# A change to a kernel

A Trainium2 kernel in Tile. Each change is traced through the code before it is run; then its result is given, and at the end why.

## The inputs

From the reference program:

~~~python
D_MODEL = 1024
BATCH = 1
SEQ = 1024
DEPTH = 1
GRID_W = 64
CTX_LEN = 256
D_POOL = 1024
POOL_GROUPS = 4
POOL_WINDOWS = (2, 4, 8, 16)
POOL_GW = D_POOL // POOL_GROUPS
D_LRU = 1024
LRU_BLOCKS = 8
LRU_BW = D_LRU // LRU_BLOCKS
LRU_CONV_W = 4
LRU_C = 8.0
D_FF = 3 * D_MODEL
FFN_CONV_W = 3
N_MOD = 6
EPS = 1e-6
D_IN = D_POOL + 2 * D_LRU + 2 * D_MODEL
SPLITS = (D_POOL, D_POOL + D_LRU, D_POOL + 2 * D_LRU, D_POOL + 2 * D_LRU + D_MODEL)
kernel_name = 'hybrid_pool_rglru_convffn_dit_block'
_drawn_inputs = setup_inputs
def setup_inputs(seed: int = 0) -> dict:
    key = jax.random.key(seed)
    ks = jax.random.split(key, 32)
    f32 = jnp.float32
    def nrm(k, shape, scale):
        return jax.random.normal(k, shape, f32) * scale
    p_lam = jax.random.uniform(ks[19], (DEPTH, 2, D_LRU), f32, 0.9, 0.999)
    return {
        'x': nrm(ks[0], (BATCH, SEQ, D_MODEL), 1.0),
        'c': nrm(ks[1], (BATCH, D_MODEL), 1.0),
        'ctx': nrm(ks[2], (BATCH, CTX_LEN, D_MODEL), 1.0),
        'c_ctx': nrm(ks[3], (D_MODEL,), 1.0),
        'w_mod': nrm(ks[4], (DEPTH, D_MODEL, N_MOD * D_MODEL), D_MODEL ** -0.5),
        'b_mod': nrm(ks[5], (DEPTH, N_MOD * D_MODEL), 0.01),
        'g_pre_mix': 1.0 + nrm(ks[6], (DEPTH, D_MODEL), 0.05),
        'g_post_mix': 1.0 + nrm(ks[7], (DEPTH, D_MODEL), 0.05),
        'g_pre_ffn': 1.0 + nrm(ks[8], (DEPTH, D_MODEL), 0.05),
        'g_post_ffn': 1.0 + nrm(ks[9], (DEPTH, D_MODEL), 0.05),
        'w_in': nrm(ks[10], (DEPTH, D_MODEL, D_IN), D_MODEL ** -0.5),
        'pool_w': nrm(ks[11], (DEPTH, POOL_GROUPS, POOL_GW, POOL_GW), POOL_GW ** -0.5),
        'pool_scale': 1.0 + nrm(ks[12], (DEPTH, D_POOL), 0.1),
        'lru_conv_w': nrm(ks[13], (DEPTH, LRU_CONV_W, D_LRU), LRU_CONV_W ** -0.5),
        'lru_conv_b': nrm(ks[14], (DEPTH, D_LRU), 0.01),
        'lru_wa': nrm(ks[15], (DEPTH, 2, LRU_BLOCKS, LRU_BW, LRU_BW), LRU_BW ** -0.5),
        'lru_ba': nrm(ks[16], (DEPTH, 2, D_LRU), 0.01),
        'lru_wx': nrm(ks[17], (DEPTH, 2, LRU_BLOCKS, LRU_BW, LRU_BW), LRU_BW ** -0.5),
        'lru_bx': nrm(ks[18], (DEPTH, 2, D_LRU), 0.01),
        'lru_lambda': jnp.log(p_lam) - jnp.log1p(-p_lam),
        'w_proj_pool': nrm(ks[20], (DEPTH, D_POOL, D_MODEL), D_POOL ** -0.5),
        'w_proj_lru': nrm(ks[21], (DEPTH, D_LRU, D_MODEL), D_LRU ** -0.5),
        'w_out': nrm(ks[22], (DEPTH, D_MODEL, D_MODEL), D_MODEL ** -0.5),
        'w_up': nrm(ks[23], (DEPTH, D_MODEL, 2 * D_FF), D_MODEL ** -0.5),
        'ffn_conv_w': nrm(ks[24], (DEPTH, FFN_CONV_W, FFN_CONV_W, 1, D_FF), 1.0 / FFN_CONV_W),
        'ffn_conv_b': nrm(ks[25], (DEPTH, D_FF), 0.01),
        'w_down': nrm(ks[26], (DEPTH, D_FF, D_MODEL), D_FF ** -0.5),
    }
def setup_inputs(seed=0):
    import zlib
    import numpy as np
    out = dict(_drawn_inputs(seed))
    spreads = {}
    factors = {'ctx': 22.851,
     'b_mod': 3.164,
     'lru_conv_b': 6.088,
     'lru_ba': 64.0,
     'lru_bx': 39.628,
     'ffn_conv_b': 8.0}
    for name, (base, spread) in spreads.items():
        noise = np.random.default_rng([zlib.crc32(name.encode()), seed]).standard_normal(out[name].shape)
        drawn = base * np.exp(spread * noise) if base else spread * noise
        out[name] = __import__('jax').numpy.asarray(drawn.astype(out[name].dtype))
    for name, factor in factors.items():
        out[name] = (out[name] * factor).astype(out[name].dtype)
    return out
~~~

## The kernel

This version passes the check below.

~~~python
from contextlib import ExitStack
import concourse.bass as bass
import concourse.tile as tile
from concourse import mybir
from concourse.masks import make_identity
from concourse._compat import with_exitstack
F32 = mybir.dt.float32
F32R = mybir.dt.float32r
AF = mybir.ActivationFunctionType
ALU = mybir.AluOpType
PSUM = bass.MemoryType.PSUM
D = 1024
SEQ = 1024
CTX = 256
P = 128
KT = 8
ROWS = 16
COLS = 64
NF = 24
NB = 8
WINDOWS = (2, 4, 8, 16)
EPS = 1e-6
SX = SEQ + CTX
_VEC_PARTS = [
    ("b_mod", 16), ("g_pre_mix", 8), ("pool_scale", 8), ("lru_conv_w", 32), ("lru_conv_b", 8),
    ("lru_ba", 16), ("lru_bx", 16), ("lam", 16), ("ffn_conv_w", 216), ("ffn_conv_b", 24), ("cc", 16),
]
VOFF = {}
_o = 0
for _n, _w in _VEC_PARTS:
    VOFF[_n] = _o
    _o += _w
NV = _o
@with_exitstack
def block_kernel(ctx: ExitStack, tc: tile.TileContext, x, cx, vecs, rowv, icnt, w_mod1, w_mod, w_in, pool_w,
                 lru_w, w_pp, w_pl, w_out, w_up, w_down, out):
    nc = tc.nc
    V, A, G, T = nc.vector, nc.scalar, nc.gpsimd, nc.tensor
    cpool = ctx.enter_context(tc.tile_pool(name="cpool", bufs=1))
    gpool = ctx.enter_context(tc.tile_pool(name="gpool", bufs=1))
    small = ctx.enter_context(tc.tile_pool(name="small", bufs=1))
    H = lambda name: gpool.tile([P, 2, KT, 2, 512], F32R, name=name, tag="H")
    vec = cpool.tile([P, NV], F32, name="vec")
    nc.sync.dma_start(vec, vecs)
    def vcol(name, i, n=1):
        return vec[:, VOFF[name] + i:VOFF[name] + i + n]
    ident = cpool.tile([P, P], F32, name="ident")
    make_identity(nc, ident)
    yl_d = tc.dram_tile([KT, P, 2, SEQ], F32, name="yl_d")
    yp_d = tc.dram_tile([KT, P, 2, SEQ], F32, name="yp_d")
    sg_d = tc.dram_tile([KT, P, 2, SEQ], F32, name="sg_d")
    gl_d = tc.dram_tile([KT, P, SEQ], F32, name="gl_d")
    m_d = tc.dram_tile([KT, P, 2, SEQ], F32, name="m_d")
    x1_d = tc.dram_tile([SEQ, D], F32, name="x1_d")
    row_d = tc.dram_tile([4, D], F32, name="row_d")
    nm = [0]
    def uid(s):
        nm[0] += 1
        return f"{s}{nm[0]}"
    def f32(ap):
        return ap.bitcast(F32)
    def split(hi, lo, src):
        A.copy(hi, src)
        V.tensor_sub(lo, src, f32(hi))
    def load_w(src, n=1024, tag="whl", bufs=3, pool=None, raw=None):
        if raw is None:
            raw = gpool.tile([P, n], F32, name=uid("raw"), tag="raw", bufs=3)
        nc.sync.dma_start(raw, src)
        w = (pool or gpool).tile([P, 2, n], F32R, name=uid("whl"), tag=tag, bufs=bufs)
        split(w[:, 0, :], w[:, 1, :], raw)
        return w
    def rstd_of(ss, n):
        nb = 3 if n == 1 else 1
        ms = small.tile([P, n], F32, name=uid("ms"), tag=f"ms{n}", bufs=nb)
        V.tensor_scalar(ms, ss, 1.0 / D, EPS, op0=ALU.mult, op1=ALU.add)
        y = small.tile([P, n], F32, name=uid("rs"), tag=f"rs{n}", bufs=nb)
        A.activation(y, ms, AF.Sqrt)
        V.reciprocal(y, y)
        q = small.tile([P, n], F32, name=uid("q"), tag=f"q{n}", bufs=nb)
        V.tensor_mul(q, y, y)
        V.tensor_mul(q, q, ms)
        V.tensor_scalar(q, q, -0.5, 1.5, op0=ALU.mult, op1=ALU.add)
        V.tensor_mul(y, y, q)
        return y
    cs = cpool.tile([P, KT, 2], F32, name="cs")
    ccv = vcol("cc", 0, 16).rearrange("p (k s) -> p k s", s=2)
    S1 = cpool.tile([P, KT, 2], F32, name="S1")
    B1 = cpool.tile([P, KT, 2], F32, name="B1")
    n4 = cpool.tile([P, 16], F32, name="n4")
    p4 = cpool.tile([P, 16], F32, name="p4")
    n8 = cpool.tile([P, 16], F32, name="n8")
    hba = vcol("lru_ba", 0, 32)
    def normed_rows(src, tok_tile, dst, junk, pt_tile, n_tok):
        tiles = []
        ss = small.tile([P, n_tok], F32, name=uid("ss"), tag=f"ss{n_tok}")
        for j in range(n_tok):
            xs = tok_tile()
            nc.sync.dma_start(xs, src[j * P:(j + 1) * P, :])
            A.activation(junk(), xs.rearrange("p (a b) -> p a b", b=512), AF.Square, accum_out=ss[:, j:j + 1])
            tiles.append(xs)
        r = rstd_of(ss, n_tok)
        for j, xs in enumerate(tiles):
            V.tensor_scalar(xs, xs, r[:, j:j + 1], None, op0=ALU.mult)
            for a in range(2):
                pt = pt_tile()
                for k in range(4):
                    T.transpose(pt[:, k, :], xs[:, (4 * a + k) * P:(4 * a + k + 1) * P], ident)
                cp = A.copy if a == 0 else V.tensor_copy
                cp(dst[:, 4 * a:4 * a + 4, j * P:(j + 1) * P], pt)
    def modulate(dst_hi, dst_lo, src, k, which):
        A.activation(dst_hi, src, AF.Identity, scale=S1[:, k, which:which + 1], bias=B1[:, k, which:which + 1])
        G.tensor_scalar(src, src, S1[:, k, which:which + 1], B1[:, k, which:which + 1],
                        op0=ALU.mult, op1=ALU.add)
        V.tensor_sub(dst_lo, src, f32(dst_hi))
    hx = H("hx")
    zctx = tc.tile_pool(name="zc", bufs=1, reuse_waits="tile")
    zc = zctx.__enter__()
    hc = [zc.tile([P, KT, CTX], F32R, name=f"hc{i}", tag=f"hc{i}") for i in range(2)]
    p1ctx = tc.tile_pool(name="z1p", bufs=3, space=PSUM, reuse_waits="tile")
    pp = p1ctx.__enter__()
    pt_tile = lambda: pp.tile([P, 4, P], F32, name=uid("pt"), tag="py", bufs=2)
    with tc.tile_pool(name="z0", bufs=1, reuse_waits="tile") as zp:
        sg = small.tile([P, 16], F32, name="sgc", tag="t16")
        A.activation(sg, vcol("cc", 0, 16), AF.Sigmoid)
        V.tensor_mul(cs, ccv, sg.rearrange("p (k s) -> p k s", s=2))
        csr = zp.tile([P, 2, KT, 2], F32R, name="csr", tag="csr")
        split(csr[:, 0], csr[:, 1], cs)
        xT = [zp.tile([P, KT, 512], F32, name=f"xT{h}", tag=f"xT{h}") for h in range(2)]
        w4 = lambda: zp.tile([P, 1024], F32, name=uid("w4"), tag="w4", bufs=7)
        junk = lambda: hx[:, 1, 0:2, 0, :]
        bm = vcol("b_mod", 0, 16)
        pre = []
        def mod_block(j):
            mt = pp.tile([P, 512], F32, name=uid("mt"), tag="py", bufs=2)
            for a in range(2):
                wm = w4()
                nc.sync.dma_start(wm, w_mod1[j, a])
                wmr = zp.tile([P, 2, 1024], F32R, name=uid("wmr"), tag="wmr", bufs=3)
                split(wmr[:, 0, :], wmr[:, 1, :], wm)
                for kk in range(4):
                    for i, (ci, wi) in enumerate(((0, 0), (0, 1), (1, 0))):
                        T.matmul(mt[0:2, 0:256], csr[:, ci, 4 * a + kk, :], wmr[:, wi, kk * 256:(kk + 1) * 256],
                                 start=(a == 0 and kk == 0 and i == 0), stop=(a == 1 and kk == 3 and i == 2))
            msb = zp.tile([2, 256], F32, name=uid("msb"), tag="msb", bufs=2)
            V.tensor_copy(msb, mt[0:2, 0:256])
            for a in range(2):
                T.transpose(mt[:, 256 + 2 * a:258 + 2 * a], msb[:, a * P:(a + 1) * P], ident[0:2, 0:2])
            V.tensor_scalar(B1[:, j, :], mt[:, 256:258], bm[:, j:j + 1], None, op0=ALU.add)
            V.tensor_scalar(S1[:, j, :], mt[:, 258:260], bm[:, 8 + j:9 + j], 1.0, op0=ALU.add, op1=ALU.add)
            V.tensor_scalar(S1[:, j, :], S1[:, j, :], vcol("g_pre_mix", j), None, op0=ALU.mult)
        def mod_x(h, k):
            modulate(hx[:, h, k, 0, :], hx[:, h, k, 1, :], xT[h][:, k, :], k, 0)
        X0, XJ, WJ = 2, 7, 2
        for j in range(KT):
            if j == X0:
                normed_rows(x[0:512, :], w4, xT[0], junk, pt_tile, 4)
                for k in range(j):
                    mod_x(0, k)
            if j == XJ:
                normed_rows(x[512:1024, :], w4, xT[1], junk, pt_tile, 4)
                for k in range(j):
                    mod_x(1, k)
            mod_block(j)
            if j >= X0:
                mod_x(0, j)
            if j >= XJ:
                mod_x(1, j)
            if j == WJ:
                pre = [load_w(w_in[u]) for u in (6, 7, 22)]
    def unit_mm(ps, w, act, n_act=2, extra=None, half_outer=False):
        wv = w.rearrange("p h (k c) -> p h k c", c=P)
        mm = None
        if half_outer:
            for h in range(n_act):
                for k in range(KT):
                    for i, (wi, ai) in enumerate(((0, 0), (0, 1), (1, 0))):
                        mm = T.matmul(ps[:, h * 512:(h + 1) * 512], wv[:, wi, k, :], act(h, k, ai),
                                      start=(k == 0 and i == 0), stop=(k == KT - 1 and i == 2))
            return mm
        for k in range(KT):
            for i, (wi, ai) in enumerate(((0, 0), (0, 1), (1, 0))):
                st, sp = (k == 0 and i == 0), (k == KT - 1 and i == 2)
                for h in range(n_act):
                    mm = T.matmul(ps[:, h * 512:(h + 1) * 512], wv[:, wi, k, :], act(h, k, ai), start=st, stop=sp)
                if extra is not None:
                    mm = T.matmul(extra[0], wv[:, wi, k, :], extra[1](k, ai), start=st, stop=sp)
        return mm
    hx_act = lambda h, k, i: hx[:, h, k, i, :]
    ones = cpool.tile([P, P], F32, name="ones")
    G.memset(ones, 1.0)
    def mod_steps(zp, pp, rng, nbuf):
        def row(i):
            t = gpool.tile([1, D], F32, name=uid("rowb"), tag="raw", bufs=3)
            nc.sync.dma_start(t, rowv[i:i + 1, :])
            return t
        for j in rng:
            acc = zp.tile([P, D], F32, name=uid("acc"), tag="acc", bufs=1)
            for k in range(KT):
                raw = gpool.tile([P, D], F32, name=uid("rawm"), tag="raw", bufs=3)
                nc.sync.dma_start(raw, w_mod[k * P:(k + 1) * P, j * D:(j + 1) * D])
                if k == 0:
                    V.tensor_scalar(acc, raw, cs[:, k, 0:1], None, op0=ALU.mult)
                else:
                    V.scalar_tensor_tensor(acc, raw, cs[:, k, 0:1], acc, op0=ALU.mult, op1=ALU.add)
                yield
            ps = pp.tile([P, SEQ], F32, name=uid("pm"), tag="pu", bufs=nbuf)
            for h in range(2):
                T.matmul(ps[:, h * 512:(h + 1) * 512], ones, acc[:, h * 512:(h + 1) * 512],
                         start=True, stop=True)
            o = acc[0:1, :]
            V.tensor_add(o, ps[0:1, :], row(j))
            if j == 0:
                V.tensor_mul(o, o, row(4))
            elif j == 2:
                V.scalar_tensor_tensor(o, o, 1.0, row(5), op0=ALU.add, op1=ALU.mult)
            elif j == 3:
                V.tensor_mul(o, o, row(6))
            G.dma_start(row_d[j:j + 1, :], o)
            yield
    def some(gen, n):
        for _ in range(n):
            next(gen, None)
    with tc.tile_pool(name="z1", bufs=1, reuse_waits="tile") as zp:
        n_unit = [0]
        mods = mod_steps(zp, pp, (0, 1), 3)
        wload = lambda u: pre.pop(0) if pre else load_w(w_in[u])
        def gate_unit(which, c):
            w = wload(24 + 8 * which + c)
            ps = pp.tile([P, SEQ], F32, name=uid("pg"), tag="pu")
            mm = unit_mm(ps, w, hx_act)
            s = zp.tile([P, SEQ], F32, name=uid("sg"), tag="sg", bufs=2)
            A.activation(s, ps, AF.Tanh, scale=0.5)
            G.dma_start(sg_d[c, :, which, :], s)
            return mm
        ds, pws, invs = {}, {}, {}
        def pool_unit(c):
            g = c // 2
            w = WINDOWS[g]
            wt = wload(c)
            ps = pp.tile([P, SEQ], F32, name=uid("pu"), tag="pu")
            n_unit[0] += 1
            mm = unit_mm(ps, wt, hx_act, half_outer=n_unit[0] <= NHO)
            pr = w // 2
            nr = ROWS + w - 1
            up = zp.tile([P, nr, COLS], F32, name=uid("up"), tag="up", bufs=2)
            G.memset(up[:, 0:pr, :], 0.0)
            if nr > pr + ROWS:
                G.memset(up[:, pr + ROWS:nr, :], 0.0)
            A.copy(up[:, pr:pr + ROWS, :], ps.rearrange("p (r w) -> p r w", w=COLS))
            if c % 2 == 0:
                inv = zp.tile([P, SEQ], F32, name=uid("inv"), tag="inv")
                nc.sync.dma_start(inv, icnt[g:g + 1, :].to_broadcast([P, SEQ]))
                praw = zp.tile([P, 512], F32, name=uid("praw"), tag="praw")
                nc.sync.dma_start(praw, pool_w[g])
                pw = zp.tile([P, 2, 512], F32R, name=uid("pw"), tag="pw", bufs=1)
                split(pw[:, 0, :], pw[:, 1, :], praw)
                pws[g] = pw.rearrange("p h (o k c) -> p h o k c", o=2, k=2)
                invs[g] = inv
            inv = invs[g]
            ncl = COLS + w - 1
            q = zp.tile([P, ROWS, ncl], F32, name=uid("q"), tag="q", bufs=2)
            G.memset(q[:, :, 0:pr], 0.0)
            if ncl > pr + COLS:
                G.memset(q[:, :, pr + COLS:ncl], 0.0)
            xa = zp.tile([P, 2048], F32, name=uid("xa"), tag="xa", bufs=2)
            cur, n, step = up, nr, 1
            while step < w:
                n -= step
                if 2 * step == w:
                    dst = q[:, :, pr:pr + COLS]
                else:
                    dst = xa[:, 0:n * COLS].rearrange("p (r w) -> p r w", w=COLS)
                V.tensor_add(dst, cur[:, 0:n, :], cur[:, step:step + n, :])
                cur, step = dst, 2 * step
            n, step = ncl, 1
            xv = xa[:, 0:SEQ].rearrange("p (r w) -> p r w", w=COLS)
            while step < w:
                n -= step
                dst = xv if 2 * step == w else q[:, :, 0:n]
                V.tensor_add(dst, q[:, :, 0:n], q[:, :, step:step + n])
                step *= 2
            V.tensor_mul(xa[:, 0:SEQ], xa[:, 0:SEQ], inv)
            V.tensor_sub(xv, xv, up[:, pr:pr + ROWS, :])
            d = zp.tile([P, 2, SEQ], F32R, name=uid("d"), tag="d", bufs=2)
            split(d[:, 0, :], d[:, 1, :], xa[:, 0:SEQ])
            ds[c] = d
            return mm
        def ug_unit(c):
            wu = wload(16 + c)
            pu = pp.tile([P, SEQ], F32, name=uid("pu"), tag="pu")
            n_unit[0] += 1
            mm = unit_mm(pu, wu, hx_act, half_outer=n_unit[0] <= NHO)
            gl = zp.tile([P, SEQ], F32, name=uid("gl"), tag="sg", bufs=2)
            A.activation(gl, pu, AF.Gelu_apprx_tanh)
            G.dma_start(gl_d[c], gl)
            return mm
        def pool_out(g, after):
            pw = pws.pop(g)
            for o in range(2):
                c = 2 * g + o
                yp = zp.tile([P, 2, SEQ], F32R, name=uid("yp"), tag="yp", bufs=1)
                for h in range(2):
                    hs = slice(h * 512, (h + 1) * 512)
                    ps = pp.tile([P, 512], F32, name=uid("pw"), tag="py", bufs=2)
                    with tc.issue_after(after.ins):
                        for k in range(2):
                            for i, (wi, ai) in enumerate(((0, 0), (0, 1), (1, 0))):
                                T.matmul(ps, pw[:, wi, o, k, :], ds[2 * g + k][:, ai, hs],
                                         start=(k == 0 and i == 0), stop=(k == 1 and i == 2))
                    A.activation(yp[:, 0, hs], ps, AF.Copy, scale=vcol("pool_scale", c))
                    V.scalar_tensor_tensor(yp[:, 1, hs], ps, vcol("pool_scale", c), f32(yp[:, 0, hs]),
                                           op0=ALU.mult, op1=ALU.subtract)
                G.dma_start(yp_d[c], f32(yp))
        def ctx_norm():
            xcT = zp.tile([P, KT, CTX], F32, name="xcT", tag="xa", bufs=2)
            normed_rows(cx, lambda: zp.tile([P, D], F32, name=uid("xs"), tag="sg", bufs=2), xcT,
                        lambda: pp.tile([P, 2, 512], F32, name=uid("jk"), tag="pu"), pt_tile, 2)
            for k in range(KT):
                modulate(hc[0][:, k, :], hc[1][:, k, :], xcT[:, k, :], k, 1)
        NHO = 2
        SEQN = "p6 p7 u6 g6 u7 g7 p4 o3 p5 u4 c m u5 m p2 o2 p3 u2 m u3 m p0 o1 p1 u0 m u1 m o0".split()
        mm = None
        for s_ in SEQN:
            kind, n = s_[0], int(s_[1:] or 0)
            if kind == "p":
                mm = pool_unit(n)
            elif kind == "u":
                mm = ug_unit(n)
            elif kind == "g":
                mm = gate_unit(0, n)
            elif kind == "o":
                pool_out(n, mm)
            elif kind == "c":
                ctx_norm()
            else:
                some(mods, 3)
    lam = vcol("lam", 0, 16)
    tt = lambda s: small.tile([P, 16], F32, name=uid(s), tag=s, bufs=1)
    e = tt("sp_e")
    V.tensor_scalar(e, lam, -1.0, None, op0=ALU.mult)
    V.tensor_tensor(e, e, lam, op=ALU.min)
    A.activation(e, e, AF.Exp)
    u1 = tt("sp_u")
    V.tensor_scalar(u1, e, 1.0, None, op0=ALU.add)
    l1 = tt("sp_l")
    A.activation(l1, u1, AF.Ln)
    V.tensor_scalar(u1, u1, -1.0, None, op0=ALU.add)
    eq = tt("sp_q")
    V.tensor_scalar(eq, u1, 0.0, None, op0=ALU.is_equal)
    V.tensor_add(u1, u1, eq)
    V.reciprocal(u1, u1)
    V.tensor_mul(l1, l1, u1)
    V.tensor_add(l1, l1, eq)
    V.tensor_mul(l1, l1, e)
    V.tensor_scalar(u1, lam, -1.0, 0.0, op0=ALU.mult, op1=ALU.max)
    V.tensor_add(l1, l1, u1)
    V.tensor_scalar(p4, l1, 4.0, None, op0=ALU.mult)
    V.tensor_scalar(n4, l1, -4.0, None, op0=ALU.mult)
    V.tensor_scalar(n8, l1, -8.0, None, op0=ALU.mult)
    V.tensor_scalar(hba, hba, 0.5, None, op0=ALU.mult)
    p1ctx.__exit__(None, None, None)
    with tc.tile_pool(name="z2", bufs=1, reuse_waits="tile") as zp, \
            tc.tile_pool(name="z2p", bufs=1, space=PSUM, reuse_waits="tile") as pp:
        hc_act = lambda k, i: hc[i][:, k, :]
        def gate_unit(which, c):
            w = load_w(w_in[24 + 8 * which + c])
            ps = pp.tile([P, SEQ], F32, name=uid("pg"), tag="pu", bufs=2)
            unit_mm(ps, w, hx_act)
            s = zp.tile([P, SEQ], F32, name=uid("sg"), tag="sg", bufs=2)
            A.activation(s, ps, AF.Tanh, scale=0.5)
            G.dma_start(sg_d[c, :, which, :], s)
        LC = SEQ
        def lru_in(c):
            xp = zp.tile([P, 2, SX], F32R, name=uid("xp"), tag="xp", bufs=1)
            xc = zp.tile([P, SX], F32, name=uid("xc"), tag="xc", bufs=2)
            wt = load_w(w_in[8 + c])
            wg = load_w(lru_w[c], 512, tag="wg", bufs=1, pool=zp).rearrange("p h (m c) -> p h m c", c=P)
            ps = pp.tile([P, SEQ], F32, name=uid("pu"), tag="pu", bufs=2)
            pc = pp.tile([P, CTX], F32, name=uid("pc"), tag="pcu")
            unit_mm(ps, wt, hx_act, extra=(pc, hc_act))
            cw = lambda j: vcol("lru_conv_w", j * 8 + c)
            for o, n, p in ((0, SEQ, ps), (LC, CTX, pc)):
                A.activation(xc[:, o:o + n], p, AF.Identity, scale=cw(2), bias=vcol("lru_conv_b", c))
                for j, s in ((0, 2), (1, 1)):
                    V.scalar_tensor_tensor(xc[:, o + s:o + n], p[:, 0:n - s], cw(j), xc[:, o + s:o + n],
                                           op0=ALU.mult, op1=ALU.add)
                V.scalar_tensor_tensor(xc[:, o:o + n - 1], p[:, 1:n], cw(3), xc[:, o:o + n - 1],
                                       op0=ALU.mult, op1=ALU.add)
            split(xp[:, 0, :], xp[:, 1, :], xc)
            return xp, xc, wg
        def lru_scan(c, xp, xc, wg):
            th2 = zp.tile([P, 2, SX], F32, name=uid("th"), tag="th", bufs=1)
            rs, is_ = [], []
            for d in range(2):
                for m, boff, tag in ((d, 0, "r"), (2 + d, 16, "i")):
                    alt = c == KT - 1 and m != d
                    pg = pp.tile([P, SEQ], F32, name=uid("pg"), tag="pu" if alt else "pg", bufs=2 if alt else 1)
                    pgc = pp.tile([P, CTX], F32, name=uid("pc"), tag="pcu" if alt else "pc")
                    for i, (wi, ai) in enumerate(((0, 0), (0, 1), (1, 0))):
                        for h in range(2):
                            T.matmul(pg[:, h * 512:(h + 1) * 512], wg[:, wi, m, :],
                                     xp[:, ai, h * 512:(h + 1) * 512], start=(i == 0), stop=(i == 2))
                        T.matmul(pgc, wg[:, wi, m, :], xp[:, ai, LC:SX], start=(i == 0), stop=(i == 2))
                    t = zp.tile([P, SX], F32, name=uid(tag), tag=tag, bufs=3 if tag == "i" else 2)
                    bc = hba[:, boff + d * 8 + c:boff + d * 8 + c + 1]
                    A.activation(t[:, 0:SEQ], pg, AF.Tanh, scale=0.5, bias=bc)
                    A.activation(t[:, LC:SX], pgc, AF.Tanh, scale=0.5, bias=bc)
                    (rs if tag == "r" else is_).append(t)
                r, i_ = rs[d], is_[d]
                cv = lambda t: t[:, d * 8 + c:d * 8 + c + 1]
                V.scalar_tensor_tensor(i_, i_, 1.0, xc, op0=ALU.add, op1=ALU.mult)
                th = th2[:, d, :]
                A.activation(th, r, AF.Tanh, scale=cv(p4), bias=cv(p4))
                A.activation(r, r, AF.Exp, scale=cv(n4), bias=cv(n4))
                a2 = zp.tile([P, SX], F32, name=uid("a2"), tag="a2", bufs=1)
                G.tensor_mul(a2, r, r)
                V.scalar_tensor_tensor(th, a2, 1.0, th, op0=ALU.add, op1=ALU.mult)
            A.activation(th2, th2, AF.Sqrt, scale=0.25)
            for d in range(2):
                r, i_, th = rs[d], is_[d], th2[:, d, :]
                V.tensor_mul(th, th, i_)
                if d == 0:
                    V.tensor_tensor_scan(i_[:, LC:SX], r[:, LC:SX], th[:, LC:SX], 0.0, op0=ALU.mult, op1=ALU.add)
                    V.tensor_tensor_scan(i_[:, 0:SEQ], r[:, 0:SEQ], th[:, 0:SEQ], i_[:, SX - 1:SX],
                                         op0=ALU.mult, op1=ALU.add)
                else:
                    rv = lambda t, a, b: t[:, a:b][:, ::-1]
                    V.tensor_tensor_scan(rv(i_, LC, SX), rv(r, LC, SX), rv(th, LC, SX), 0.0,
                                         op0=ALU.mult, op1=ALU.add)
                    V.tensor_tensor_scan(rv(i_, 0, SEQ), rv(r, 0, SEQ), rv(th, 0, SEQ), i_[:, LC:LC + 1],
                                         op0=ALU.mult, op1=ALU.add)
            gl = zp.tile([P, SEQ], F32, name=uid("gl"), tag="gl", bufs=1)
            nc.sync.dma_start(gl, gl_d[c])
            y = is_[0][:, 0:SEQ]
            V.tensor_add(y, y, is_[1][:, 0:SEQ])
            V.tensor_mul(y, y, gl)
            yl = zp.tile([P, 2, SEQ], F32R, name=uid("yl"), tag="ylp")
            split(yl[:, 0, :], yl[:, 1, :], y)
            G.dma_start(yl_d[c], f32(yl))
        gq = [(0, c) for c in range(6)] + [(1, c) for c in range(KT)]
        mods = mod_steps(zp, pp, (2, 3), 2)
        cur = lru_in(0)
        for c in range(KT):
            some(mods, 3)
            nxt = lru_in(c + 1) if c + 1 < KT else None
            lru_scan(c, *cur)
            cur = nxt
            if len(gq) > 6:
                gate_unit(*gq.pop(0))
    zctx.__exit__(None, None, None)
    pq = ctx.enter_context(tc.tile_pool(name="pq", bufs=1, space=PSUM, reuse_waits="tile"))
    def pbank(tag, shape=None):
        return pq.tile(shape or [P, D], F32, name=uid("p" + tag), tag=tag, bufs=2 if tag == "b" else 1)
    with tc.tile_pool(name="pj", bufs=1, reuse_waits="tile") as zp:
        NSG, NMQ = 5, 2
        yps = []
        for c in range(KT):
            t = zp.tile([P, 2, SEQ], F32R, name=uid("yps"), tag="big", bufs=8)
            G.dma_start(t, yp_d[c])
            yps.append(t)
        for j, (which, c) in enumerate(gq):
            w = load_w(w_in[24 + 8 * which + c])
            ps = pbank("bbcdbb"[j])
            unit_mm(ps, w, hx_act)
            s = zp.tile([P, SEQ], F32, name=uid("sg"), tag="mq", bufs=NMQ)
            A.activation(s, ps, AF.Tanh, scale=0.5)
            G.dma_start(sg_d[c, :, which, :], s)
        hy = H("hy")
        for c in range(KT):
            for i in range(2):
                G.dma_start(hy[:, :, c, i, :], yl_d[c, :, i, :].rearrange("p (h t) -> p h t", h=2))
        mps = {}
        def sg_load(which, c):
            s = zp.tile([P, SEQ], F32, name=uid("sgp"), tag="sgp", bufs=NSG)
            nc.sync.dma_start(s, sg_d[c, :, which, :])
            return s
        def pp_unit(c):
            s = sg_load(0, c)
            w = load_w(w_pp[c])
            ps = pbank("cd"[c % 2])
            unit_mm(ps, w, lambda h, k, i: yps[k][:, i, h * 512:(h + 1) * 512])
            V.scalar_tensor_tensor(s, s, 1.0, ps, op0=ALU.add, op1=ALU.mult)
            mps[c] = s
        def pl_unit(c):
            mp = mps.pop(c)
            s = sg_load(1, c)
            w = load_w(w_pl[c])
            ps = pbank("b")
            unit_mm(ps, w, lambda h, k, i: hy[:, h, k, i, :])
            V.scalar_tensor_tensor(s, s, 1.0, ps, op0=ALU.add, op1=ALU.mult)
            V.tensor_add(s, s, mp)
            mh = zp.tile([P, SEQ], F32R, name=uid("mh"), tag="mq", bufs=NMQ)
            ml = zp.tile([P, SEQ], F32R, name=uid("ml"), tag="mq", bufs=NMQ)
            A.activation(mh, s, AF.Copy, scale=0.5)
            V.scalar_tensor_tensor(ml, s, 0.5, f32(mh), op0=ALU.mult, op1=ALU.subtract)
            G.dma_start(m_d[c, :, 0, :], f32(mh))
            G.dma_start(m_d[c, :, 1, :], f32(ml))
            return mh, ml
        wo = []
        for c in range(4):
            pp_unit(c)
        for c in range(KT):
            m_last = pl_unit(c)
            if c < 4:
                pp_unit(c + 4)
            if c >= 4 and c < 6:
                for k in range(4 * c - 16, 4 * c - 12):
                    wo.append(load_w(w_out[k * P:(k + 1) * P, :], tag="big", bufs=8, pool=zp))
        bcs = []
        for j in range(3):
            t = zp.tile([P, D], F32, name=f"bc{j}", tag=f"bc{j}")
            nc.sync.dma_start(t, row_d[j:j + 1, :].to_broadcast([P, D]))
            bcs.append(t)
        ga1g, B2, S2 = bcs
        h2 = H("h2")
        xos = []
        LATE = 5
        def h2_tile(t, after):
            pt = pbank("c", [P, KT, P])
            with tc.issue_after(after.ins):
                for k in range(KT):
                    T.transpose(pt[:, k, :], xos[t][:, k * P:(k + 1) * P], ident)
            hs_, o = t // 4, (t % 4) * P
            n = 4 if t == 7 else KT
            for k in range(0, KT, n):
                hi, lo = h2[:, hs_, k:k + n, 0, o:o + P], h2[:, hs_, k:k + n, 1, o:o + P]
                A.copy(hi, pt[:, k:k + n, :])
                V.tensor_sub(lo, pt[:, k:k + n, :], f32(hi))
        for t in range(8):
            mh = [zp.tile([P, KT, P], F32R, name=uid("mH"), tag="sgp", bufs=NSG) for i in range(2)]
            nl = KT - 1 if t < 2 else KT
            for i in range(2):
                G.dma_start(mh[i][:, 0:nl, :], m_d[0:nl, :, i, t * P:(t + 1) * P].rearrange("c p s -> p c s"))
                if t < 2:
                    V.tensor_copy(mh[i][:, nl, :], f32(m_last[i][:, t * P:(t + 1) * P]))
            ps = pbank("b")
            for k in range(KT):
                for i, (ai, wi) in enumerate(((0, 0), (0, 1), (1, 0))):
                    for h in range(2):
                        mm = T.matmul(ps[:, h * 512:(h + 1) * 512], mh[ai][:, k, :], wo[k][:, wi, h * 512:(h + 1) * 512],
                                 start=(k == 0 and i == 0), stop=(k == KT - 1 and i == 2))
            xr = gpool.tile([P, D], F32, name=uid("xr"), tag="raw", bufs=3)
            nc.sync.dma_start(xr, x[t * P:(t + 1) * P, :])
            xo = zp.tile([P, D], F32, name=uid("xo"), tag="mq", bufs=NMQ)
            ss = small.tile([P, 1], F32, name=uid("ss"), tag="ss1", bufs=3)
            A.activation(xo, ps, AF.Square, accum_out=ss)
            r = rstd_of(ss, 1)
            V.scalar_tensor_tensor(xo, ps, r[:, 0:1], ga1g, op0=ALU.mult, op1=ALU.mult)
            V.tensor_add(xr, xr, xo)
            G.dma_start(x1_d[t * P:(t + 1) * P, :], xr)
            ss = small.tile([P, 1], F32, name=uid("ss"), tag="ss1", bufs=3)
            A.activation(xo, xr, AF.Square, accum_out=ss)
            r = rstd_of(ss, 1)
            hp = xo if t >= LATE else xr
            V.scalar_tensor_tensor(hp, xr, r[:, 0:1], S2, op0=ALU.mult, op1=ALU.mult)
            V.tensor_add(hp, hp, B2)
            xos.append(hp)
            if t >= 2:
                h2_tile(t - 2, mm)
        h2_act = lambda h, k, i: h2[:, h, k, i, :]
        def half(ps, w, h):
            wv = w.rearrange("p h (k c) -> p h k c", c=P)
            for k in range(KT):
                for i, (wi, ai) in enumerate(((0, 0), (0, 1), (1, 0))):
                    mm = T.matmul(ps[:, h * 512:(h + 1) * 512], wv[:, wi, k, :], h2_act(h, k, ai),
                                  start=(k == 0 and i == 0), stop=(k == KT - 1 and i == 2))
            return mm
        w0 = [load_w(w_up[f], raw=zp.tile([P, 1024], F32, name=uid("raw"), tag="sgp", bufs=NSG)) for f in (0, NF)]
        ps0 = [pbank("b"), pbank("b")]
        h2_tile(6, half(ps0[0], w0[0], 0))
        h2_tile(7, half(ps0[1], w0[1], 0))
    with tc.tile_pool(name="ff", bufs=1, reuse_waits="tile") as zp:
        facc = [zp.tile([P, D], F32, name=f"facc{t}", tag=f"facc{t}") for t in range(8)]
        gu = {}
        def up_unit(f):
            if f == 0:
                pg, pu = ps0
                half(pg, w0[0], 1)
                half(pu, w0[1], 1)
            else:
                wgt = load_w(w_up[f])
                pg = pbank("c")
                wu = load_w(w_up[NF + f])
                pu = pbank("d")
                unit_mm(pg, wgt, h2_act)
                unit_mm(pu, wu, h2_act)
            gc = zp.tile([P, 2, SEQ], F32, name=uid("gc"), tag="gc", bufs=3)
            cw = lambda i, j: vcol("ffn_conv_w", (i * 3 + j) * NF + f)
            A.copy(gc[:, 0, :], pg)
            A.activation(gc[:, 1, :], pg, AF.Identity, scale=cw(1, 1), bias=vcol("ffn_conv_b", f))
            gv = gc[:, 0, :].rearrange("p (r w) -> p r w", w=COLS)
            cv = gc[:, 1, :].rearrange("p (r w) -> p r w", w=COLS)
            for i in range(3):
                for j in range(3):
                    if i == 1 and j == 1:
                        continue
                    dr, dc = i - 1, j - 1
                    r0, r1 = max(0, -dr), ROWS - max(0, dr)
                    c0, c1 = max(0, -dc), COLS - max(0, dc)
                    o = cv[:, r0:r1, c0:c1]
                    V.scalar_tensor_tensor(o, gv[:, r0 + dr:r1 + dr, c0 + dc:c1 + dc], cw(i, j), o,
                                           op0=ALU.mult, op1=ALU.add)
            A.activation(gc[:, 0, :], gc[:, 1, :], AF.Gelu_apprx_tanh)
            V.tensor_mul(gc[:, 1, :], gc[:, 0, :], pu)
            g2 = zp.tile([P, 2, SEQ], F32R, name=uid("gu"), tag="gu", bufs=4)
            split(g2[:, 0, :], g2[:, 1, :], gc[:, 1, :])
            gu[f] = g2
        def down(fs):
            ws = [load_w(w_down[f * P:(f + 1) * P, :], tag="wd", bufs=2, pool=zp) for f in fs]
            first, last = fs[0] == 0, fs[-1] == NF - 1
            ga = None
            if last:
                ga = zp.tile([P, D], F32, name="ga2g", tag="gc", bufs=3)
                nc.sync.dma_start(ga, row_d[3:4, :].to_broadcast([P, D]))
                xrs = []
                for q in range(3):
                    t2 = gpool.tile([P, 2, D], F32, name=uid("xr"), tag="whl", bufs=3)
                    nc.sync.dma_start(t2, x1_d[2 * q * P:2 * (q + 1) * P, :].rearrange("(a p) d -> p a d", p=P))
                    xrs += [t2[:, 0, :], t2[:, 1, :]]
                for t in (6, 7):
                    t1 = gpool.tile([P, D], F32, name=uid("xr"), tag="raw", bufs=3)
                    nc.sync.dma_start(t1, x1_d[t * P:(t + 1) * P, :])
                    xrs.append(t1)
            for t in range(8):
                ps = pbank("b")
                n = 3 * len(fs)
                for q, f in enumerate(fs):
                    for i, (ai, wi) in enumerate(((0, 0), (0, 1), (1, 0))):
                        for h in range(2):
                            T.matmul(ps[:, h * 512:(h + 1) * 512], gu[f][:, ai, t * P:(t + 1) * P],
                                     ws[q][:, wi, h * 512:(h + 1) * 512],
                                     start=(q == 0 and i == 0), stop=(q * 3 + i == n - 1))
                if first:
                    A.copy(facc[t], ps)
                    continue
                V.tensor_add(facc[t], facc[t], ps)
                if last:
                    xr = xrs[t]
                    ss = small.tile([P, 1], F32, name=uid("ss"), tag="ss1", bufs=3)
                    jk = zp.tile([P, D], F32, name=uid("jk"), tag="gc", bufs=3)
                    A.activation(jk, facc[t], AF.Square, accum_out=ss)
                    r = rstd_of(ss, 1)
                    V.scalar_tensor_tensor(facc[t], facc[t], r[:, 0:1], ga, op0=ALU.mult, op1=ALU.mult)
                    (V if t == 7 else G).tensor_add(xr, xr, facc[t])
                    nc.sync.dma_start(out[t * P:(t + 1) * P, :], xr)
        for f in range(NF):
            up_unit(f)
            if f % 2 == 1 and f >= 3:
                down((f - 3, f - 2))
        down((NF - 2, NF - 1))
_ORDER = ["x", "cx", "vecs", "rowv", "icnt", "w_mod1", "w_mod", "w_in", "pool_w", "lru_w", "w_pp", "w_pl",
          "w_out", "w_up", "w_down"]
def _layout(inputs):
    import numpy as np
    a = {k: np.asarray(v) for k, v in inputs.items()}
    def units(w):
        n = w.shape[1] // P
        return np.ascontiguousarray(w.reshape(KT, P, n, P).transpose(2, 1, 0, 3).reshape(n, P, KT * P))
    def cols(v):
        v = v.reshape(-1, P)
        return v.T
    parts = {
        "b_mod": cols(a["b_mod"][0][:2 * D]),
        "g_pre_mix": cols(a["g_pre_mix"][0]),
        "pool_scale": cols(a["pool_scale"][0]),
        "lru_conv_w": cols(a["lru_conv_w"][0]),
        "lru_conv_b": cols(a["lru_conv_b"][0]),
        "lru_ba": cols(a["lru_ba"][0]),
        "lru_bx": cols(a["lru_bx"][0]),
        "lam": cols(a["lru_lambda"][0]),
        "ffn_conv_w": cols(a["ffn_conv_w"][0]),
        "ffn_conv_b": cols(a["ffn_conv_b"][0]),
        "cc": np.stack([a["c"][0].reshape(KT, P), a["c_ctx"].reshape(KT, P)], axis=2).transpose(1, 0, 2).reshape(P, 16),
    }
    vecs = np.ascontiguousarray(np.concatenate([parts[n] for n, _ in _VEC_PARTS], axis=1))
    rowv = np.ascontiguousarray(np.stack(
        [a["b_mod"][0][(2 + j) * D:(3 + j) * D] for j in range(4)]
        + [a["g_post_mix"][0], a["g_pre_ffn"][0], a["g_post_ffn"][0]]))
    icnt = np.zeros((4, SEQ), np.float32)
    for g, w in enumerate(WINDOWS):
        def cnt(n):
            p = np.arange(n)
            return np.clip(p + w - w // 2, 0, n) - np.clip(p - w // 2, 0, n)
        icnt[g] = (1.0 / (cnt(ROWS)[:, None] * cnt(COLS)[None, :])).reshape(-1).astype(np.float32)
    wm1 = np.ascontiguousarray(
        a["w_mod"][0][:, :2 * D].reshape(2, 4, P, 2, KT, P).transpose(4, 0, 2, 1, 3, 5).reshape(KT, 2, P, 1024))
    pw = a["pool_w"][0].reshape(4, 2, P, 2, P).transpose(0, 2, 3, 1, 4).reshape(4, P, 512)
    wa, wx = a["lru_wa"][0], a["lru_wx"][0]
    lw = np.stack([wa[0], wa[1], wx[0], wx[1]], axis=2).reshape(NB, P, 512)
    return {
        "x": np.ascontiguousarray(a["x"][0]), "cx": np.ascontiguousarray(a["ctx"][0]),
        "vecs": vecs, "rowv": rowv, "icnt": icnt,
        "w_mod1": wm1, "w_mod": np.ascontiguousarray(a["w_mod"][0][:, 2 * D:]), "w_in": units(a["w_in"][0]),
        "pool_w": np.ascontiguousarray(pw), "lru_w": np.ascontiguousarray(lw),
        "w_pp": units(a["w_proj_pool"][0]), "w_pl": units(a["w_proj_lru"][0]),
        "w_out": np.ascontiguousarray(a["w_out"][0]), "w_up": units(a["w_up"][0]),
        "w_down": np.ascontiguousarray(a["w_down"][0]),
    }
def kernel(**inputs):
    import numpy as np
    import concourse.bacc as _bacc
    from concourse.bass_utils import run_bass_kernel_spmd as _run
    nc = _bacc.Bacc("TRN2", target_bir_lowering=False, num_devices=1)
    data = _layout(inputs)
    arrays, args = {}, []
    for name in _ORDER:
        arr = data[name]
        arrays[f"in_{name}_dram"] = arr
        args.append(nc.dram_tensor(f"in_{name}_dram", arr.shape, mybir.dt.from_np(arr.dtype), kind="ExternalInput").ap())
    args.append(nc.dram_tensor("out_0_dram", (SEQ, D), F32, kind="ExternalOutput").ap())
    with tile.TileContext(nc) as tc:
        block_kernel(tc, *args)
    r = _run(nc, [arrays], core_ids=[0])
    return np.asarray(r.results[0]["out_0_dram"]).reshape(1, SEQ, D)
~~~

## The check

Each version is built for the chip and then run in the instruction-level simulator with its race detector on. The run must end, and the outputs must be finite and agree with the reference within bounds. A version can fail by a data race, a semaphore race, a deadlock, NaN or inf, wrong values, a read of memory that it has not written, or a refusal by the build. The simulator fills memory that was never written with NaN and refuses most reads of bytes that still belong to an earlier tile. Tile gives a tile its slot at its first write; tiles of one tag take their slots in the order in which the code first writes them, while other ready work may be reordered; a deadlock over slots is found when the kernel is built.

## Change 1, to the kernel above

~~~diff
--- before.py
+++ after.py
@@ -90,23 +90,22 @@
     p4 = cpool.tile([P, 16], F32, name="p4")
     n8 = cpool.tile([P, 16], F32, name="n8")
     hba = vcol("lru_ba", 0, 32)
-    def normed_rows(src, tok_tile, dst, junk, pt_tile, n_tok):
-        tiles = []
-        ss = small.tile([P, n_tok], F32, name=uid("ss"), tag=f"ss{n_tok}")
-        for j in range(n_tok):
-            xs = tok_tile()
+    def norm_rows(src, tiles, junk):
+        ss = small.tile([P, len(tiles)], F32, name=uid("ss"), tag=f"ss{len(tiles)}")
+        for j, xs in enumerate(tiles):
             nc.sync.dma_start(xs, src[j * P:(j + 1) * P, :])
-            A.activation(junk(), xs.rearrange("p (a b) -> p a b", b=512), AF.Square, accum_out=ss[:, j:j + 1])
-            tiles.append(xs)
-        r = rstd_of(ss, n_tok)
+            A.activation(junk, xs.rearrange("p (a b) -> p a b", b=512), AF.Square, accum_out=ss[:, j:j + 1])
+        r = rstd_of(ss, len(tiles))
         for j, xs in enumerate(tiles):
             V.tensor_scalar(xs, xs, r[:, j:j + 1], None, op0=ALU.mult)
-            for a in range(2):
+    def transpose_rows(tiles, dst, pt_tile, n):
+        for j, xs in enumerate(tiles):
+            for a in range(0, KT, n):
                 pt = pt_tile()
-                for k in range(4):
-                    T.transpose(pt[:, k, :], xs[:, (4 * a + k) * P:(4 * a + k + 1) * P], ident)
+                for k in range(n):
+                    T.transpose(pt[:, k, :], xs[:, (a + k) * P:(a + k + 1) * P], ident)
                 cp = A.copy if a == 0 else V.tensor_copy
-                cp(dst[:, 4 * a:4 * a + 4, j * P:(j + 1) * P], pt)
+                cp(dst[:, a:a + n, j * P:(j + 1) * P], pt)
     def modulate(dst_hi, dst_lo, src, k, which):
         A.activation(dst_hi, src, AF.Identity, scale=S1[:, k, which:which + 1], bias=B1[:, k, which:which + 1])
         G.tensor_scalar(src, src, S1[:, k, which:which + 1], B1[:, k, which:which + 1],
@@ -127,7 +126,8 @@
         split(csr[:, 0], csr[:, 1], cs)
         xT = [zp.tile([P, KT, 512], F32, name=f"xT{h}", tag=f"xT{h}") for h in range(2)]
         w4 = lambda: zp.tile([P, 1024], F32, name=uid("w4"), tag="w4", bufs=7)
-        junk = lambda: hx[:, 1, 0:2, 0, :]
+        junk = hx[:, 1, 0:2, 0, :]
+        pt0 = [pp.tile([P, KT, P], F32, name=uid("pt"), tag="pu") for _ in range(4)]
         bm = vcol("b_mod", 0, 16)
         pre = []
         def mod_block(j):
@@ -153,11 +153,15 @@
         X0, XJ, WJ = 2, 7, 2
         for j in range(KT):
             if j == X0:
-                normed_rows(x[0:512, :], w4, xT[0], junk, pt_tile, 4)
+                tiles = [w4() for _ in range(4)]
+                norm_rows(x[0:512, :], tiles, junk)
+                transpose_rows(tiles, xT[0], lambda: pt0.pop(0), KT)
                 for k in range(j):
                     mod_x(0, k)
             if j == XJ:
-                normed_rows(x[512:1024, :], w4, xT[1], junk, pt_tile, 4)
+                tiles = [w4() for _ in range(4)]
+                norm_rows(x[512:1024, :], tiles, junk)
+                transpose_rows(tiles, xT[1], pt_tile, 4)
                 for k in range(j):
                     mod_x(1, k)
             mod_block(j)
@@ -223,7 +227,7 @@
     with tc.tile_pool(name="z1", bufs=1, reuse_waits="tile") as zp:
         n_unit = [0]
         mods = mod_steps(zp, pp, (0, 1), 3)
-        wload = lambda u: pre.pop(0) if pre else load_w(w_in[u])
+        wload = lambda u: wq.pop(0)
         def gate_unit(which, c):
             w = wload(24 + 8 * which + c)
             ps = pp.tile([P, SEQ], F32, name=uid("pg"), tag="pu")
@@ -298,7 +302,8 @@
             pw = pws.pop(g)
             for o in range(2):
                 c = 2 * g + o
-                yp = zp.tile([P, 2, SEQ], F32R, name=uid("yp"), tag="yp", bufs=1)
+                tag = ("xa", 2) if c == 1 else ("yp", 1)
+                yp = zp.tile([P, 2, SEQ], F32R, name=uid("yp"), tag=tag[0], bufs=tag[1])
                 for h in range(2):
                     hs = slice(h * 512, (h + 1) * 512)
                     ps = pp.tile([P, 512], F32, name=uid("pw"), tag="py", bufs=2)
@@ -311,17 +316,31 @@
                     V.scalar_tensor_tensor(yp[:, 1, hs], ps, vcol("pool_scale", c), f32(yp[:, 0, hs]),
                                            op0=ALU.mult, op1=ALU.subtract)
                 G.dma_start(yp_d[c], f32(yp))
+        ctx_t = {}
         def ctx_norm():
+            xs = zp.tile([P, 2, D], F32, name="xs", tag="yp", bufs=1)
             xcT = zp.tile([P, KT, CTX], F32, name="xcT", tag="xa", bufs=2)
-            normed_rows(cx, lambda: zp.tile([P, D], F32, name=uid("xs"), tag="sg", bufs=2), xcT,
-                        lambda: pp.tile([P, 2, 512], F32, name=uid("jk"), tag="pu"), pt_tile, 2)
+            ctx_t["x"], ctx_t["T"] = [xs[:, 0, :], xs[:, 1, :]], xcT
+            norm_rows(cx, ctx_t["x"], xcT[:, 0:4, :].rearrange("p (a b) c -> p a (b c)", a=2))
+        def ctx_mod(after):
+            xcT = ctx_t["T"]
+            with tc.issue_after(after.ins):
+                transpose_rows(ctx_t["x"], xcT, pt_tile, 4)
             for k in range(KT):
                 modulate(hc[0][:, k, :], hc[1][:, k, :], xcT[:, k, :], k, 1)
         NHO = 2
-        SEQN = "p6 p7 u6 g6 u7 g7 p4 o3 p5 u4 c m u5 m p2 o2 p3 u2 m u3 m p0 o1 p1 u0 m u1 m o0".split()
+        steps = "p6 p7 u6 g6 u7 g7 p4 o3 p5 u4 c m u5 t m p2 o2 p3 u2 m u3 m p0 o1 p1 u0 m u1 m o0".split()
+        base = {"p": 0, "u": 16, "g": 24}
+        order = [base[s_[0]] + int(s_[1:]) for s_ in steps if s_[0] in base]
+        wq = pre
+        n_ld = len(pre)
         mm = None
-        for s_ in SEQN:
+        for s_ in steps:
             kind, n = s_[0], int(s_[1:] or 0)
+            if kind in base:
+                while n_ld < len(order) and len(wq) < 3:
+                    wq.append(load_w(w_in[order[n_ld]]))
+                    n_ld += 1
             if kind == "p":
                 mm = pool_unit(n)
             elif kind == "u":
@@ -332,6 +351,8 @@
                 pool_out(n, mm)
             elif kind == "c":
                 ctx_norm()
+            elif kind == "t":
+                ctx_mod(mm)
             else:
                 some(mods, 3)
     lam = vcol("lam", 0, 16)
~~~

### Trace

1. The hunks, in order.
- `normed_rows` splits into `norm_rows` (load, Square into a fixed `junk` AP, scale) and `transpose_rows` (n transposes per PSUM tile, one copy).
- `junk` becomes a plain AP. Four tiles `pt0` of [P,8,128] F32 are declared in `pp`, tag "pu", pool bufs=3.
- j==2 uses four `w4` tiles and `pt0` with n=8; j==7 uses `pt_tile` ("py") with n=4.
- `wload` pops from `wq`.
- `yp` for c==1 takes tag "xa", bufs 2.
- `ctx_norm`: `xs` [P,2,1024] F32 in tag "yp"; junk is part of `xcT` ("xa"). The new `ctx_mod` transposes and modulates.
- `steps` gains "t" after "u5"; "whl" weights load ahead, up to three in `wq`.

2. `transpose_rows`, n=8. `range(0,8,8)` gives a=0 only: one `pt` per token tile, four pops for four tiles. k runs 0..7; `pt[:,k,:]` is 512 bytes, so k=0..3 fill the first bank and k=4..7 the second, with no output crossing a bank. `A.copy(dst[:,0:8,j*128:(j+1)*128], pt)` has shape [P,8,128] on both sides. `h2_tile` already runs `A.copy(hi, pt[:, k:k + n, :])` over two banks, and the Trainium skill, Advanced Engine Details and Errata, states that trn2 can read several PSUM banks in one instruction. With n=4, a=0,4 reproduce the old indices 4a. The values are unchanged.

3. Do four `pt0` tiles in three slots deadlock? A slot is given at the first write. `pt0[3]` needs the slot of `pt0[0]`, released after its `A.copy`, which depends only on its own eight transposes. No cycle. PSUM: "pu" stays 4 KiB × 3 = 6 banks, "py" 2 × 1 bank, 8 in all as before. All `pt0` writes come before the first `pu` write in code order.

4. `w4` slots: four live token tiles out of seven, as before. `junk` still writes `hx[:,1,0:2,0,:]` ahead of `mod_x(1,k)` in program order. Closed.

5. `wq`. `order` = 6,7,22,30,23,31,4,5,20,21,2,3,18,19,0,1,16,17, which is 18 units, and `pre` = 6,7,22 matches the first three. `wq` is assigned in the enclosing function before the lambda is first called.
- p6: len 3, no load, pop 6.
- p7: load 30, pop 7.
- u6: load 23, pop 22.
- g6: load 31, pop 30 = 24+6.
- p2 (index 10): load index 12 (18), pop 2.
- p1 (index 15): load 17, n_ld=18, pop 1.
- u0 pops 16, u1 pops 17.
Every pop equals the index the unit asks for.

6. Do "whl" slots (bufs 3) cycle? The load at unit i is weight i+2, which takes the slot of weight i−1, whose readers are the matmuls of unit i−1, earlier in code. Those matmuls need a "pu" slot, freed by ACT or DVE work that also comes earlier. Every wait points backwards. "raw" tiles are consumed at once by `split`, or by `mod_steps` before its `yield`. Between a weight's write and its use no other "whl" tile is created in z1. Entering z2, `wq` is empty.

7. Tag "yp", bufs 1, 8 KiB, and `xs` is also 2×1024×4 = 8 KiB. First writes in order: o3 (`yp` c=6, c=7), `xs` at c, then o2 (c=4). `xs` waits for the `G.dma_start(yp_d[7], ...)` store, which is earlier in code. `xs` is last read by the transposes at t; o2 comes after t. Between c and t lie only m and u5, which use "raw", "acc", "pu", "whl" and "sg", none of them "yp". No cycle.

8. Tag "xa", bufs 2, 8 KiB. Order of first writes: xa(p6), xa(p7), xa(p4), xa(p5), `xcT`, xa(p2), and so on. `xcT` is first written by the Square at c and needs xa(p4) or xa(p5) released; their last reader is `split(d...)`, earlier in code. It stays live through t. xa(p2) takes the other slot, and xa(p3) waits at most for the modulates at t, which precede it. Closed.

9. The junk view `xcT[:,0:4,:]` of [P,8,256], rearranged "(a b) c -> a (b c)" with a=2, is [P,2,512] with contiguous b,c, matching the input [P,2,512]. An F32 SBUF output is legal for ScalarE. Do the junk squares survive into `hc`? `transpose_rows` writes `dst[:,a:a+4,j*128:(j+1)*128]` for a=0,4 and j=0,1, covering all 8×256 elements before `modulate` reads them. The first copies come after the Squares through data: Square → `ss` → `r` → scaled `xs` → transpose → copy. No stale or unwritten bytes are read.

10. `issue_after(after.ins)` at t. `mm` is the last matmul of u5, since "t" comes right after u5. The edge binds the instructions on TensorE, the 16 transposes. Does u5 depend on them? Its inputs are weight 21, `hx`, and a "pu" slot, none from `ctx_mod`. The weight loaded at u5 depends on unit u4 only. "py" order: the o3 tiles, four `pt`, then the o2 tiles; each `pt` is released by its own copy. The edge has no path back. `S1`, `B1` column 1 were written in z0, and `hc` is written before z2 reads it.

11. `yp` for c==1, in o0, the last step: g=0, o=1. Shape [P,2,1024] F32R is 8 KiB, equal to the "xa" size, with bufs 2 as the tag's other tiles. For p0 and p1, w=2: the row loop writes `q` directly and the column loop writes `xv`, so both xa tiles are written and then released after `split`. `yp` waits for one of them, earlier in code. Both halves of both planes are written for h=0,1 before `G.dma_start(yp_d[1], f32(yp))`. Mixing F32 and F32R tiles in one tag already occurs with "mq" (`s`, `mh`) and "whl" (`t2`), and each tile here is written under its own dtype before use.

12. Space and removals. No tag grows and none is added in SBUF: `xs` leaves "sg" for "yp", and the junk leaves "pu". The removed PSUM junk tiles and "sg" tiles only shorten those tags' queues. No manual semaphores exist in the change.

13. Weighing. No fault follows from the printed lines. The riskiest new access is the junk write into `xcT`, followed by its reuse as the transpose target across u5. It is closed by `cp(dst[:, a:a + n, j * P:(j + 1) * P], pt)`, which overwrites every element after the Squares. Next is the prefetch on "whl", closed by `len(wq) < 3`. The forecast is a pass.

Verdict before the run: it passes the check (chance of passing: 88 in 100).

### Result

The version passed the check.

## Why change 1 passed

A near version produced NaN or inf:

~~~text
NonfiniteError: row_d_79 has 131072 nan elements, 100%
~~~

From that version to this one:

~~~diff
--- before.py
+++ after.py
@@ -330,5 +330,5 @@
                 modulate(hc[0][:, k, :], hc[1][:, k, :], xcT[:, k, :], k, 1)
         NHO = 2
-        steps = "p6 p7 u6 g6 u7 g7 p4 o3 p5 u4 c u5 t m p2 o2 p3 u2 m u3 m p0 o1 p1 u0 m u1 m o0".split()
+        steps = "p6 p7 u6 g6 u7 g7 p4 o3 p5 u4 c m u5 t m p2 o2 p3 u2 m u3 m p0 o1 p1 u0 m u1 m o0".split()
         base = {"p": 0, "u": 16, "g": 24}
         order = [base[s_[0]] + int(s_[1:]) for s_ in steps if s_[0] in base]
~~~

The new `steps` string keeps six "m" entries, and that count has no slack. The rule comes from the code. `mods = mod_steps(zp, pp, (0, 1), 3)` yields 8 times in the k loop and once after `G.dma_start(row_d[j:j + 1, :], o)`. That is 9 per row and 18 for two rows. Each "m" runs `some(mods, 3)`, so six give exactly 18 steps, and the 18th emits the store of row 1. Nothing drains the generator later, because z2 rebinds `mods` to rows (2, 3), where 8 × 3 = 24 steps cover the 18 needed. The kernel before the change also had six in `SEQN`.

The near version lacks the "m" between "c" and "u5". Five entries give 15 steps: 9 for row 0, then k = 0..5 of row 1. Row 1 of `row_d` is never stored. `nc.sync.dma_start(t, row_d[j:j + 1, :].to_broadcast([P, D]))` at j = 1, which loads `B2`, then reads unwritten DRAM, and the simulator fills that with NaN. The broadcast has 128 × 1024 = 131072 elements, matching the message's count and its 100%. The message names no row; by the count above, row 1 is the only one left unwritten. On a chip `B2` would hold whatever those bytes contained (not run).

The trace in hindsight. Steps 3, 5, 7, 8 and 9 decided the forecast by closing the slot, weight-order and junk risks. No step counted the "m" entries against the 18 yields, so step 13 left out the check the near version failed.

Step 6: "no other "whl" tile is created" between a weight's write and use is false. Two are created for most weights: weight i+2 sees i+3 and i+4 loaded first. Three slots hold them.

Step 10: "depends on unit u4 only" is false. That load also needs a "raw" slot, freed by a read in the preceding "m". This wait also points backwards.

The pass settles for build and simulator that "pu", "whl", "yp" and "xa" form no slot cycle.

To carry over. When a change rewrites a schedule string that advances a generator a fixed number of steps per entry, count the steps granted against the yields needed to reach the generator's last store. Leftover steps emit nothing, and the later reader gets unwritten memory.
